# A change to a kernel

A Trainium2 kernel in raw Bass. Each change is traced through the code before it is run; then its result is given, and at the end why.

## The inputs

From the reference program:

~~~python
D_MODEL = 1024
BATCH = 1
SEQ = 256
DEPTH = 2
N_MIXERS = 2
N_RG_LAYERS = (DEPTH + 1) // 2
N_NSA_LAYERS = DEPTH // 2
RMS_EPS = 1e-6
D_FF = 4 * D_MODEL
D_RNN = D_MODEL
RG_BLOCKS = 4
RG_BLOCK_W = D_RNN // RG_BLOCKS
CONV_W = 4
RG_C = 8.0
N_HEADS = 16
HEAD_DIM = D_MODEL // N_HEADS
N_KV_GROUPS = 4
HEADS_PER_GROUP = N_HEADS // N_KV_GROUPS
CMP_LEN = 32
CMP_STRIDE = 16
CMP_RATIO = CMP_LEN // CMP_STRIDE
SLC_LEN = 64
N_SELECT = 16
WINDOW = 512
Q_BLOCK = 128
Q_COLS = N_HEADS * HEAD_DIM
KV_COLS = N_KV_GROUPS * HEAD_DIM
GATE_COLS = 3 * N_HEADS
NSA_IN_COLS = Q_COLS + 6 * KV_COLS + GATE_COLS
ALIBI_MAX = 8.0
NEG_INF = -1e30
FORCE_BONUS = 1e4
CHUNK = 64
N_A = DEPTH // 2
N_B = DEPTH - N_A
ALPHA = (2.0 * DEPTH) ** 0.25
BETA = (8.0 * DEPTH) ** -0.25
A_HEAD_DIM = 64
A_HEADS = D_MODEL // A_HEAD_DIM
LORA_W = 64
LORA_A = 64
LORA_G = 128
GN_EPS = 64e-5
B_HEAD_DIM = 64
B_HEADS = D_MODEL // (2 * B_HEAD_DIM)
SUBLN_EPS = 1e-5
REL_BUCKETS = 32
REL_MAX_DIST = 128
def setup_inputs(seed=0):
    out = dict(first_inputs(seed))
    for name, value in second_inputs(seed + 1).items():
        if name != "x":
            out[name + "_2"] = value
    return out
def setup_inputs(seed=0):
    import zlib
    import numpy as np
    out = dict(_drawn_inputs(seed))
    spreads = {}
    factors = {'norm_mix': 4.052,
     'norm_final': 2.861,
     'rg_b_a': 8.0,
     'rg_b_x': 8.0,
     'nsa_b_gate': 51.377,
     'nsa_pe_k': 60.474,
     'nsa_pe_v': 39.862,
     'a_w1_2': 5.345,
     'a_w2_2': 5.247,
     'a_a0_2': 6.697,
     'a_lnx_g_2': 16.612,
     'a_lnx_b_2': 44.118,
     'b_lam_2': 3.976,
     'b_subln_g_2': 5.523,
     'norm_ffn': 3.864}
    for name, (base, spread) in spreads.items():
        noise = np.random.default_rng([zlib.crc32(name.encode()), seed]).standard_normal(out[name].shape)
        drawn = base * np.exp(spread * noise) if base else spread * noise
        out[name] = __import__('jax').numpy.asarray(drawn.astype(out[name].dtype))
    for name, factor in factors.items():
        out[name] = (out[name] * factor).astype(out[name].dtype)
    return out
~~~

## The kernel

This version passes the check below. Parts that the changes do not touch are left out, as marked.

~~~python
import math
from contextlib import ExitStack
import concourse.bass as bass
import numpy as np
from concourse import mybir
P = 128
D = 1024
T = 256
NC = D // P
FF = 4 * D
TILE = 4096
RING = 3
# ... lines 13 to 20 left out
DH = 64
CMP_LEN, CMP_STRIDE = 32, 16
NCMP = T // CMP_STRIDE - 1
CH = 64
NT = T // CH
# ... lines 26 to 41 left out
_n, _order = 0, []
for _name in TILE_ORDER:
    if QUARTERS.get(_name, 4):
        SPLIT_AT[_name] = _n
        HIGH_SLOT[_name] = len(_order) % 2
        PAIR_BEFORE[_name] = _order[-2] if len(_order) > 1 else None
        _n += QUARTERS.get(_name, 4)
        _order.append(_name)
PARAM_COLS = [("conv_w", 32), ("conv_b", 8), ("b_a", 8), ("b_x", 8), ("lam", 8),
              ("b_gate", 1), ("pe", 2 * CMP_LEN), ("w2", 2 * DH),
              ("mu", 48), ("w0", 8), ("a0", 8), ("k_k", 8), ("k_a", 8), ("r_k", 8), ("lnx_g", 8), ("lnx_b", 8),
              ("da_lam", 4), ("subln_g", 1), ("rel_bias", 8), ("w_gate", 8 * 48)]
PARAM_AT, NPARAM = {}, 0
for _n, _w in PARAM_COLS:
    PARAM_AT[_n] = (NPARAM, _w)
# ... lines 57 to 63 stand in the diff
    NCONST += _w
ROW_AT = [0, 1, 2, 3, 4, 5, 7, 9, 11]
def slope(h):
    return 2.0 ** (-8.0 * (h + 1) / HEADS)
TURN, BANK, USE = {}, [], []
def _turns(name, n, first=None):
    TURN[name] = len(BANK)
    for i in range(n):
        b = (BANK[-1] + 1) % 8 if (first is None or i) and BANK else (first or 0)
        USE.append(BANK.count(b))
        BANK.append(b)
ACC, TR = {}, {}
def _norm_turns(i, order, transposes=True):
    ACC[i], TR[i] = {}, {}
    for j, half in enumerate(order):
        if j == 3 and transposes:
            for n in range(2):
                _turns(("tr", i, 0, n), 1, 4 + n)
                TR[i][(0, n)] = len(BANK) - 1
        _turns(("acc", i, half), 1, j)
        ACC[i][half] = len(BANK) - 1
# ... lines 85 to 96 left out
for _n, _w in [("rg_x0", 2), ("tv", 1), ("rg_x1", 2), (("rg_gates", 0), 4), (("rg_y", 0), 1), (("rg_gates", 1), 4),
               (("rg_y", 1), 1), (("rg_y", 2), 1), (("rg_y", 3), 1)]:
# ... lines 99 to 101 left out
for _n, _w in [("v", 2), ("c_in", 2), ("lam", 1), ("q", 4), ("c_hid", 1), ("gate", 1),
               ("c_k", 1), ("c_v", 2), ("gate_t", 1), ("c_score", 2), ("k", 2)]:
    _turns(_n, _w)
for _u in range(11):
    if _u == 2:
        _turns("c_pT", 2)
    if _u < 8:
        _turns(("score", _u), 4)
    if 2 <= _u <= 9:
        _turns(("pT", _u - 2), 4)
    if _u >= 3:
        _turns(("pv", _u - 3), 1)
_mixer_turns(1)
_mlp_turns(1)
for _n, _w in [("w_k", 4), ("w_h", 1), ("a_h", 1), ("g_h", 1), ("w_z", 4), ("a_z", 4), ("kk", 1), ("g_z", 4), ("kk_b", 4),
               ("w_r", 4), ("w_v", 4), ("bonus", 4), ("vt", 4), ("gram_b", 8), ("gram_l", 4), ("bt", 4),
               ("gram_k", 8), ("kt", 4)]:
    _turns(_n, _w)
for _l in range(1, LEVELS):
# ... lines 121 to 129 stand in the diff
for _n in [("bias", 0), ("bias", 1), ("bias", 2), ("da_q", 0), ("bias", 3), ("bias", 4), ("bias", 5), ("da_q", 1),
           ("da_k", 0), ("da_k", 1)]:
    _turns(_n, 1)
for _n, _w in [(("dscore", 0), 2), (("da_q", 2), 1), (("dscore", 1), 2), (("dpT", 0), 1), (("dpv", 0), 1),
               (("da_q", 3), 1), (("dscore", 2), 2), (("dpT", 1), 1), (("dpv", 1), 1), (("da_k", 2), 1),
               (("dscore", 3), 2), (("dpT", 2), 1), (("dpv", 2), 1), (("da_k", 3), 1)]:
    _turns(_n, _w)
for _k, _u in [("dscore", 4), ("dot", 0), ("dot", 1), ("dpT", 3), ("dpv", 3),
# ... lines 138 to 140 left out
    _turns((_k, _u), 2 if _k == "dscore" else 1, {"dscore": 2, "dpT": 4, "dpv": 5, "dot": 6 + _u % 2}[_k])
_mixer_turns(3)
_mlp_turns(3)
TURN_OF = {"rg_x0": ("rg_x0", 1), "rg_x1": ("rg_x1", 1), "rg_gates": (("rg_gates", 1), 3), "rg_y0": (("rg_y", 1), 0),
# ... lines 145 to 147 left out
           "rw_k0": ("w_k", 1), "rw_k1": ("w_k", 3), "rw_lora": ("g_z", 3), "rw_r0": ("w_r", 1), "rw_r1": ("w_r", 3),
# ... lines 149 to 151 left out
def build(nc, weights, params, consts, rows, heads, t5, x_in, out):
# ... lines 153 to 157 left out
    AX = mybir.AxisListType
    ctx = ExitStack()
    with ctx:
        def sb(name, shape, dt=f32):
            return ctx.enter_context(nc.sbuf_tensor(name, shape, dt))
        ring_at = (nc.sbuf_base + 31) // 32 * 32
        ring = sb("ring", [P, RING, TILE])
        work_at = (nc.sbuf_base + 31) // 32 * 32
        work = sb("work", [P, 17, NC * T])
        x = sb("x", [P, 2, D])
        par = sb("par", [P, NPARAM])
        con_at = (nc.sbuf_base + 31) // 32 * 32
# ... lines 170 to 176 stand in the diff
        tv_dram = nc.dram_tensor("t5_bias", [8, 384], f32, kind="Internal").ap()
        low = nc.alloc_sbuf_tensor_at("w_low", [P, RING, TILE], f32r, offset=ring_at)
        high = over("w_high", 0, [P, 2, TILE])
        act_split = over("act_split", 4, [P, NC, 2, T])
        act_raw = work[:, 4:6, :].rearrange("p a f -> p (a f)").rearrange("p (c s t) -> p c s t", c=NC, s=2)
        JUNK, XN = 14, 15
# ... lines 183 to 185 left out
        up_split = over("up_split", 6, [P, 4, 2, T])
# ... lines 187 to 192 left out
        xc_split = over("xc_split", 9, [P, NC, 2, T])
# ... lines 194 to 205 left out
        gate_split = over("gate_split", 14, [P, 2, NC * 48])
# ... lines 207 to 212 left out
        SM_HSQ, SM_HR, SM_HEPS = 568, 584, 600
        SM_NLAM, SM_GSUB, SM_LAM, SM_BGATE, SM_SP = 560, 562, 564, 566, 568
        SM_HALF_A, SM_HALF_X = 624, 632
        RW_MIX_K, RW_MIX_W, RW_MIX_A, RW_MIX_G = 4, 5, 6, 7
# ... lines 217 to 223 stand in the diff
            return work[:, i, :].rearrange("p (c n t) -> p c n t", c=NC, n=NT)
        rw_y = units(RW_Y)
        rw_ar = work[:, 4:6, :].rearrange("p a f -> p (a f)").rearrange("p (c n a t) -> p c n a t", c=NC, n=NT, a=2)
        rw_gk = work[:, 2:4, :].rearrange("p a f -> p (a f)").rearrange("p (c n t) -> p c n t", c=NC, n=NT)
        rw_gb = work[:, 8:10, :].rearrange("p a f -> p (a f)").rearrange("p (c n t) -> p c n t", c=NC, n=NT)
        rw_s = work[:, RW_X, 0:512].rearrange("p (c i) -> p c i", c=NC)
        rw_g = work[:, RW_X, 512:1024].rearrange("p (c i) -> p c i", c=NC)
        rw_u = work[:, RW_X, 1024:1536].rearrange("p (c i) -> p c i", c=NC)
        head_rstd = small[0:16, 0:T]
# ... lines 233 to 244 left out
        def sig(name):
            if name not in sems:
                sems[name] = ctx.enter_context(nc.semaphore(name))
            return sems[name]
        ln_eps, gn_eps = nst[:, 18:19], nst[:, 38:39]
        slot_full = [sig(f"slot_full{i}") for i in range(RING)]
        bank_filled = sig("bank_filled")
# ... lines 252 to 255 left out
        def col(name, i=0, n=1):
            at, w = PARAM_AT[name]
            return par[:, at + i:at + i + n]
        def cst(name, parts=slice(0, P)):
            at, w = CONST_AT[name]
            return con[parts, at:at + w]
        def buf(i, n=1):
            return work[:, i:i + n, :].rearrange("p a f -> p (a f)")
        def chunks(i):
            return work[:, i, :].rearrange("p (c t) -> p c t", c=NC)
        def view(ap, pattern):
            return bass.AP(ap.tensor, ap.offset, [list(ap.ap[0])] + [list(d) for d in pattern])
        def bank(q, n=512):
            return psum[:, BANK[q], 0:n]
        def bank2(q, a=2):
            return psum[:, BANK[q], :].rearrange("p (a t) -> p a t", a=a)
        def half(i):
            return slice(64 * i, 64 * i + 64)
        def xt(th, n):
            return x[:, th, 512 * n:512 * n + 512]
        def read_out(eng, q):
            eng.wait_ge(bank_taken[BANK[q]], USE[q] + 1)
        def tile_done(eng, name):
# ... lines 279 to 281 left out
            elif name[0:4] == "down":
# ... lines 283 to 285 left out
                else:
                    eng.wait_ge(bank_filled, ACC[2 * layer + 2][(1, 1)] + 1)
            elif name == "rw_lora":
                eng.wait_ge(bank_filled, TURN["g_z"] + 4)
# ... lines 290 to 292 left out
        class Count:
            def __init__(self, eng):
                self.eng, self.n, self.last = eng, {}, None
            def done(self, ins, name):
                self.n[name] = self.n.get(name, 0) + 1
                self.last = name
                ins.then_inc(sig(name), 1)
            def taken(self, ins, q):
                self.last = f"bank_taken{BANK[q]}"
                self.n[self.last] = USE[q] + 1
                ins.then_inc(bank_taken[BANK[q]], 1)
            def settle(self):
                self.eng.wait_ge(sig(self.last), self.n[self.last])
        block = ctx.enter_context(nc.Block())
        @block.sync
        def _(sp):
# ... lines 309 to 314 left out
            sp.dma_start(cst("ident"), consts[:, ident_at:ident_at + P]).then_inc(sig("ident_in"), 16)
# ... lines 316 to 333 left out
        def _(pe):
            mm = nc.tensor.matmul
            def open_bank(q):
                if USE[q]:
# ... lines 338 to 344 stand in the diff
                return ring[:, n % RING, :]
            def split_tile(name):
                return high[:, HIGH_SLOT[name], :], low[:, TILE_AT[name] % RING, :]
            def quarter_in(name, quarter):
                pe.wait_ge(weights_split, SPLIT_AT[name] + quarter + 1)
            def acts_in(norm, k):
                if k % 4 == 0:
                    for th in range(2):
                        read_out(pe, TR[norm][(th, k // 4)])
            def product(out, w_hi, w_lo, x_hi, x_lo, start, stop):
                mm(out, w_hi, x_hi, start=start, stop=False)
                mm(out, w_hi, x_lo, start=False, stop=False)
                return mm(out, w_lo, x_hi, start=False, stop=stop)
            def norm(i, th, warm=0, halves=(0, 1)):
                for n in halves:
                    q = TR[i][(th, n)]
                    open_bank(q)
                    if n == 0:
                        idle(q, warm)
                    pe.wait_ge(sig("normed"), 4 * i + 2 * th + n + 1)
                    for c in range(4):
                        at = 512 * n + P * c
                        src = x[:, th, at:at + P] if i >= 4 else buf(XN)[:, th * D + at:th * D + at + P]
                        last = nc.tensor.transpose(bank(q)[:, P * c:P * c + P], src, cst("ident"))
                    last.then_inc(bank_filled, 1)
            def project(name, q, src, ready=None, warm=0, beside=None, ms=range(4), second=None):
                turns = [q, second or q + 1]
                w_hi, w_lo = split_tile(name)
# ... lines 373 to 403 left out
            def project_tokens(name, turns, src, ready=None, beside=None):
                w_hi, w_lo = split_tile(name)
# ... lines 406 to 420 left out
            def project_out(name, i, src, ready=None, halves=(0, 1)):
                def front(th, k):
                    if (th, k) == (1, 5):
                        norm(i, 0)
                for n in halves:
                    project_tokens(f"{name}{n}", [ACC[i][(th, n)] for th in range(2)], src,
                                   ready if n == 0 else None, front if n else None)
            def first_half(ready):
                def once(th, k):
                    if th == 0:
                        ready(k)
                return once
            def mlp(layer, warm):
# ... lines 434 to 456 left out
                for b in range(FBLOCKS):
                    name = f"up{layer}_{b}"
                    if b:
                        w_hi, w_lo = split_tile(name)
# ... lines 461 to 471 left out
                    w_hi, w_lo = split_tile(name)
# ... lines 473 to 525 left out
            def gate_blocks(i):
                w_hi, w_lo = split_tile("rg_gates")
# ... lines 528 to 725 left out
            def head_sums(q0, src, ready=None, counts=None):
                for i in range(4):
                    q = q0 + i
                    if ready:
                        pe.wait_ge(sig(ready), counts[i])
                    open_bank(q)
                    mm(bank(q), cst("mean_head"), src[:, i * 512:i * 512 + 512],
                       start=True, stop=True).then_inc(bank_filled, 1)
            def head_rows(q, src, ready, counts):
                open_bank(q)
                for c in range(NC):
                    if c % 2 == 0:
                        pe.wait_ge(sig(ready), counts[c // 2])
                    last = mm(psum[0:16, BANK[q], 0:T], cst("head")[:, 14 - 2 * c:30 - 2 * c], src[:, c, :],
                              start=(c == 0), stop=(c == NC - 1))
                last.then_inc(bank_filled, 1)
            def head_spread(q0):
                for c in range(NC):
                    q = q0 + c // 2
                    if c % 2 == 0:
                        open_bank(q)
                    last = mm(bank2(q)[:, c % 2, :], spread[:, c * P:c * P + P], head_rstd, start=True, stop=True)
                    if c % 2:
                        last.then_inc(bank_filled, 1)
            def per_unit(q, c0, fn, width):
                open_bank(q)
                for c in range(c0, c0 + 512 // (NT * width)):
                    for tc in range(NT):
                        for hf in range(2):
                            at = ((c - c0) * NT + tc) * width
                            lhsT, rhs = fn(half(hf), c, tc)
                            last = mm(psum[half(hf), BANK[q], at:at + width], lhsT, rhs, start=True, stop=True)
                last.then_inc(bank_filled, 1)
# ... lines 759 to 768 left out
            lora_up(TURN["w_h"], w, 0, 64, slice(0, 64), chunks(RW_MIX_W), 2)
            lora_up(TURN["a_h"], w, 512, 64, slice(64, 128), chunks(RW_MIX_A), 3)
            lora_up(TURN["g_h"], w, 1024, 128, slice(0, 128), chunks(RW_MIX_G), 4)
            lora_down(TURN["w_z"], w, 2048, slice(0, 64), lora_h[0:64, 0, :], TURN["w_h"])
            lora_down(TURN["a_z"], w, 2048, slice(64, 128), lora_h[64:128, 0, :], TURN["a_h"])
            head_rows(TURN["kk"], chunks(RW_TMP), "kk_sq", [1, 1, 2, 2])
            lora_down(TURN["g_z"], w, 3072, slice(0, 128), lora_h[:, 1, :], TURN["g_h"])
            pe.wait_ge(sig("spread_in"), 16)
            pe.wait_ge(sig("kk_rstd"), 1)
            head_spread(TURN["kk_b"])
# ... lines 779 to 782 left out
                if k % 2 == 0:
                    pe.wait_ge(sig("v_split"), k // 2 + 1)
            project("rw_r0", TURN["w_r"], act_split, r_in)
            project("rw_r1", TURN["w_r"] + 2, act_split)
# ... lines 787 to 797 stand in the diff
                    chunks(RW_B)[hf, c, tc * CH:tc * CH + CH],
                    rw_ar[hf, c, tc, :, :].rearrange("p a t -> p (a t)")), 2 * CH)
            for i in range(4):
                per_unit(TURN["gram_l"] + i, 2 * i, lambda hf, c, tc: (
                    rw_ar[hf, c, tc, 0, :], chunks(RW_B)[hf, c, tc * CH:tc * CH + CH]), CH)
            for i in range(4):
                per_unit(TURN["bt"] + i, 2 * i, swap(chunks(RW_B)), CH)
            for c in range(NC):
                per_unit(TURN["gram_k"] + c, c, lambda hf, c, tc: (
                    chunks(RW_K)[hf, c, tc * CH:tc * CH + CH],
                    rw_ar[hf, c, tc, :, :].rearrange("p a t -> p (a t)")), 2 * CH)
            for i in range(4):
                per_unit(TURN["kt"] + i, 2 * i, swap(chunks(RW_K)), CH)
            def merged(q, l, c0, fn, a):
                for c in (c0, c0 + 1):
                    for tc in range(NT):
                        for hf in range(2):
                            at = 256 * a + ((c - c0) * NT + tc) * 32
                            lhsT, rhs = fn(half(hf), c, tc)
# ... lines 817 to 821 left out
            for l in range(1, LEVELS):
                for i in range(4):
# ... lines 824 to 828 left out
                    per_unit(TURN[("inv_t", l)] + i, 2 * i, lambda hf, c, tc: (
                        units(RW_LM)[hf, c, tc, :], units(RW_X)[hf, c, tc, :]), CH)
                if l == 1:
                    pe.wait_ge(sig("inv_first"), 2)
                for i in range(4):
                    read_out(pe, TURN[("inv_t", l)] + i)
                    q = TURN[("inv_xy", l)] + i
                    open_bank(q)
                    if l < LEVELS - 1:
                        merged(q, l, 2 * i, lambda hf, c, tc: (
                            rw_y[hf, c, tc, :], units(RW_T1)[hf, c, tc, :]), 0)
                    merged(q, l, 2 * i, lambda hf, c, tc: (
                        units(RW_T1)[hf, c, tc, :], rw_y[hf, c, tc, :]), 1).then_inc(bank_filled, 1)
            for i in range(4):
                read_out(pe, TURN[("inv_xy", LEVELS - 1)] + i)
                read_out(pe, TURN["vt"] + i)
                read_out(pe, TURN["bt"] + i)
# ... lines 846 to 853 stand in the diff
                    for c in range(NC):
                        for i, term in enumerate(terms):
                            for hf in range(2):
                                lhsT, rhs = term(half(hf), c)
                                last = mm(psum[half(hf), BANK[q], c * CH:c * CH + CH], lhsT, rhs,
                                          start=(first and i == 0 and c == 0), stop=(final and i == len(terms) - 1),
# ... lines 860 to 891 stand in the diff
            project_tokens("da_v1", [v + 2, v + 3], act_split)
            def beside_queries(step):
                at = {2: 0, 7: 1, 12: 2, 18: 3, 23: 4, 28: 5}
                if step in at:
# ... lines 896 to 898 left out
                    q = TURN[("bias", i)]
                    open_bank(q)
                    mm(bank(q), cst("flip"), buf(11, 2)[:, 512 * i:512 * i + 512],
                       start=True, stop=True).then_inc(bank_filled, 1)
            def da_scores(u):
                read_out(pe, TURN[("da_q", u // 2)])
                read_out(pe, TURN[("da_k", u // 2)])
                for sub in range(2):
                    q = TURN[("dscore", u)] + sub
                    open_bank(q)
                    mm(bank(q)[:, 0:P], chunks(DA_Q)[half(sub), u, 0:P], chunks(DA_K)[half(sub), u, 0:P],
# ... lines 910 to 921 left out
            def da_values(u):
# ... lines 923 to 931 left out
                mm(bank(q)[:, P:T], da_pT[:, u % 2, T:T + P], v1, start=False, stop=True).then_inc(bank_filled, 1)
# ... lines 933 to 946 left out
            def out_chunk(k):
                w_hi, w_lo = split_tile("da_o0")
# ... lines 949 to 1003 left out
        def _(act):
# ... lines 1005 to 1007 left out
            def filled(q):
                act.wait_ge(bank_filled, q + 1)
            def split(name, quarters=range(4)):
                n = TILE_AT[name]
                for quarter in quarters:
                    if n == 0:
                        act.wait_ge(sig(f"first_tile{quarter}"), 16)
                    elif quarter == 0:
                        act.wait_ge(slot_full[n % RING], 16 * (n // RING + (1 if n % RING else 0)))
                        if PAIR_BEFORE[name]:
                            tile_done(act, PAIR_BEFORE[name])
                    f = slice(1024 * quarter, 1024 * quarter + 1024)
                    A(high[:, HIGH_SLOT[name], f], ring[:, n % RING, f], ACT.Copy).then_inc(weights_high, 1)
# ... lines 1021 to 1042 left out
            def norm(i, next_tile=None):
# ... lines 1044 to 1081 left out
            def mlp(layer, next_tile):
# ... lines 1083 to 1097 left out
                for b in range(1, FBLOCKS):
                    for m in range(4):
# ... lines 1100 to 1104 left out
                        A(up_split[:, m, 0, :], up_sq[:, m, :], ACT.Copy).then_inc(sig("up_high"), 1)
# ... lines 1106 to 1109 left out
            def values_high(dst, src, i, ready, name):
                act.wait_ge(sig(ready), i + 1)
                done(A(dst[:, 2 * i:2 * i + 2, 0, :], src[:, 2 * i:2 * i + 2, 1, :], ACT.Copy), name)
# ... lines 1113 to 1119 left out
            def conv_in(i):
# ... lines 1121 to 1123 left out
                for m in range(2):
                    c = 2 * i + m
                    ins = A(chunks(RG_XC)[:, c, :], bank2(q)[:, m, :], ACT.Identity, scale=col("conv_w", 24 + c),
                            bias=col("conv_b", c))
# ... lines 1128 to 1150 left out
            def gates_in(i):
                for blk in (2 * i, 2 * i + 1):
                    for g, (dst, bias) in enumerate(((RG_R, "b_a"), (RG_I, "b_x"))):
                        q = TURN[("rg_gates", i)] + 2 * (blk % 2) + g
                        filled(q)
                        for m in range(2):
                            c = 2 * blk + m
                            ins = A(chunks(dst)[:, c, :], bank2(q)[:, m, :], ACT.Tanh, scale=0.5,
                                    bias=small[:, (SM_HALF_A if g == 0 else SM_HALF_X) + c:][:, 0:1])
# ... lines 1160 to 1231 left out
            taken(A(gate_rows, psum[0:48, BANK[q], 0:T], ACT.Tanh, scale=0.5,
                    bias=small[0:48, SM_BGATE:SM_BGATE + 1]), q)
# ... lines 1234 to 1330 left out
            for i in range(4):
                q = TURN["w_v"] + i
                taken(A(chunks(RW_V)[:, 2 * i:2 * i + 2, :], bank2(q), ACT.Copy), q)
            act.wait_ge(sig("decayed"), 4)
            for name, dst in (("vt", RW_VT), ("bt", RW_BT), ("kt", RW_KT)):
                for i in range(4):
                    q = TURN[name] + i
                    filled(q)
                    taken(A(buf(dst)[:, i * 512:i * 512 + 512], bank(q), ACT.Copy), q)
            for l in range(1, LEVELS):
                for i in range(4):
                    q = TURN[("inv_t", l)] + i
# ... lines 1343 to 1371 stand in the diff
            split("da_v1")
            def feature_major(name, dst, i, scale=1.0):
                q = TURN[(name, i)]
                filled(q)
                taken(A(chunks(dst)[:, 2 * i:2 * i + 2, :], bank2(q), ACT.Copy, scale=scale), q)
            for i in range(4):
                q = TURN["da_v"] + i
                filled(q)
                taken(A(da_v[:, i % 2, (i // 2) * 512:(i // 2) * 512 + 512], bank(q), ACT.Copy), q)
                if i % 2:
                    split("da_q0" if i == 1 else "da_k0")
            def probs(u):
                for sub in range(2):
                    read_out(act, TURN[("dscore", u)] + sub)
                    for th in range(2):
                        s = da_s[:, u % 4, sub, P * th:P + T * th]
                        at = (u % 4) * 4 + sub * 2 + th
                        ins = A(s, s, ACT.Exp, scale=-1.0, bias=small[:, SM_MAX + at:SM_MAX + at + 1],
# ... lines 1390 to 1397 left out
            def head_normed(u):
# ... lines 1399 to 1410 left out
                for th in range(2):
                    ins = A(da_heads[:, u, th, :], bank(q)[:, th * P:th * P + P], ACT.Copy,
                            scale=small[:, SM_HR + 2 * u + th:SM_HR + 2 * u + th + 1])
# ... lines 1414 to 1469 left out
        def _(dve):
# ... lines 1471 to 1473 left out
            def filled(q):
                dve.wait_ge(bank_filled, q + 1)
            def step(ins):
                done(ins, "vector_step")
            def split(name, quarters=range(4)):
                n = TILE_AT[name]
                for quarter in quarters:
                    dve.wait_ge(weights_high, SPLIT_AT[name] + quarter + 1)
                    f = slice(1024 * quarter, 1024 * quarter + 1024)
                    V.tensor_tensor(low[:, n % RING, f], ring[:, n % RING, f],
                                    high[:, HIGH_SLOT[name], f].bitcast(f32), ALU.subtract).then_inc(weights_split, 1)
# ... lines 1485 to 1530 left out
            def norm(i, next_tile=None):
                if i == 0:
                    dve.wait_ge(sig("first_row_in"), 16)
                    stats(i, 0)
                    apply(i, 0)
                    stats(i, 1)
                    apply(i, 1)
                    for th in range(2):
                        for n in range(2):
                            acts_low(i, th, n)
                        split(next_tile, [th])
                    split(next_tile, [2, 3])
                    return
                order = sorted(ACC[i], key=lambda tn: ACC[i][tn])
                for th, n in order[0:2]:
                    add_in(i, th, n)
                if next_tile:
                    split(next_tile)
                if order[2] == (0, 1):
                    add_in(i, 0, 1)
                dve.wait_ge(sig("rows_in"), 16 * i)
                stats(i, 0)
                apply(i, 0)
                if order[2] == (1, 0):
                    add_in(i, 1, 0)
                if i not in (4, 8):
                    acts_low(i, 0, 0)
                    acts_low(i, 0, 1)
                add_in(i, 1, 1)
                stats(i, 1)
                apply(i, 1)
                if i % 2:
                    split(f"down{i // 2}_0", [0, 1])
                if i not in (4, 8):
                    acts_low(i, 1, 0)
                    acts_low(i, 1, 1)
            def mlp(layer, next_tile):
# ... lines 1568 to 1584 left out
                for b in range(1, FBLOCKS):
                    for m in range(4):
# ... lines 1587 to 1593 left out
                        V.tensor_tensor(up_split[:, m, 1, :], up_sq[:, m, :], up_split[:, m, 0, :].bitcast(f32),
                                        ALU.subtract).then_inc(sig("up_split"), 1)
# ... lines 1596 to 1599 left out
            def values_low(dst, src, i, ready, name):
                dve.wait_ge(sig(ready), i + 1)
                c = slice(2 * i, 2 * i + 2)
                done(V.tensor_tensor(dst[:, c, 1, :], src[:, c, 1, :], dst[:, c, 0, :].bitcast(f32), ALU.subtract), name)
# ... lines 1604 to 1720 left out
            for kv in range(2):
                read_out(dve, TURN["c_in"] + kv)
                for c in range(2):
                    src = view(c_in[:, kv, c, :], [[1, CMP_LEN], [CMP_STRIDE, NCMP]])
# ... lines 1725 to 1807 left out
            for j in range(12):
# ... lines 1809 to 1812 left out
                if j >= 4:
                    q = TURN[("pv", j - 4)]
                    dve.wait_ge(sig("heads_high"), j - 3)
# ... lines 1816 to 1937 left out
            done(V.tensor_tensor(units_of(RW_X), units_of(RW_X), eye, ALU.add), "inv_first")
            for c in range(NC):
                q = TURN["gram_k"] + c
                filled(q)
                taken(V.tensor_tensor(rw_gk[:, c, :, :], bank2(q, NT), gram_mask, ALU.mult), q)
            step(V.tensor_tensor(y_u, gb_u[:, :, 0, :], view(cst("inv_mask"), [[0, 32], [1, CH]]), ALU.mult))
            settle()
            done(V.tensor_tensor(y_u, y_u, eye, ALU.add), "inv_first")
            settle()
            def merge_in(dst, q, l, a):
# ... lines 1948 to 1950 left out
                return V.tensor_tensor(cols, cols, got, ALU.add)
            for l in range(1, LEVELS):
                for i in range(4):
                    q = TURN[("inv_xy", l)] + i
                    filled(q)
                    if l < LEVELS - 1:
# ... lines 1957 to 1966 stand in the diff
                        taken(V.tensor_tensor(s, s, bank(q), ALU.add), q)
                    else:
                        taken(V.tensor_copy(s, bank(q)), q)
                    settle()
# ... lines 1971 to 2006 stand in the diff
            def bias_in(i):
                q = TURN[("bias", i)]
                filled(q)
                taken(V.tensor_copy(buf(9, 2)[:, 512 * i:512 * i + 512], bank(q)), q)
# ... lines 2011 to 2017 left out
            for i in range(6):
                read_out(dve, TURN[("bias", i)])
# ... lines 2020 to 2023 left out
            step(V.tensor_scalar(small[:, SM_GSUB:SM_GSUB + 1], col("subln_g"), 1.0 - LAMBDA_INIT, None, ALU.mult))
# ... lines 2025 to 2091 left out
        def _(pool):
# ... lines 2093 to 2102 left out
            def step(ins):
                done(ins, "pool_step")
                settle()
# ... lines 2106 to 2127 left out
            for u in range(16):
                if u % 2 == 0:
                    pool.wait_ge(sig("factors"), u // 2 + 1)
                for th in range(2):
# ... lines 2132 to 2134 left out
                    nc.gpsimd.tensor_tensor(s, s, view(small[:, at:at + 2], [[1, 2], [0, nk]]),
                                            ALU.mult).then_inc(sig("probs_scaled"), 1)
            next_rows(4)
            pool.dma_start(spread[:, :], heads).then_inc(sig("spread_in"), 16)
            gb_u = work[:, 8:10, :].rearrange("p a f -> p (a f)").rearrange("p (u a t) -> p u a t", a=2, t=CH)
            lm = work[:, RW_LM, :].rearrange("p (u t) -> p u t", t=CH)
            pool.wait_ge(sig("inv_first"), 1)
            for l in range(1, LEVELS):
                m = cst("inv_mask")[:, l * CH:l * CH + CH]
                for i in range(4):
                    if l > 1:
                        pool.wait_ge(bank_filled, TURN[("inv_t", l - 1)] + i + 1)
# ... lines 2147 to 2153 stand in the diff
                src = bass.AP(tv_dram.tensor, off, [[1, P], [384, 8], [1, n]])
                pool.dma_start(da_flipped[:, :, at:at + n], src).then_inc(sig("bias_in"), 16)
            next_rows(7)
            next_rows(8)
def _tiles(w):
# ... lines 2159 to 2167 left out
def _pad(a, w):
    out = np.zeros((P, w), np.float32)
# ... lines 2170 to 2173 left out
def _consts():
# ... lines 2175 to 2180 left out
    bias = np.zeros((P, 2, 2, 8, NCMP))
    for hf in range(2):
        for th in range(2):
            for j in range(8):
                dd = p + P * th - (n * CMP_STRIDE + CMP_LEN - 1)[None, :]
                bias[:, hf, th, j] = np.where(dd >= 0, -slope((2 * (j // 4) + hf) * 4 + j % 4) * dd, -MASKED)
    c["cmp_bias"] = bias.reshape(P, -1)
# ... lines 2188 to 2190 left out
    c["mean_head"] = np.kron(np.eye(2), np.full((DH, DH), 1.0 / DH))
    c["head"] = np.where(np.arange(30)[None, :] - 14 == p // DH, 1.0, 0.0)
    c["seg"] = np.broadcast_to(np.arange(T) % CH != 0, (P, T))
    s, t = (p % CH), np.arange(CH)[None, :]
    c["gram_mask"] = np.concatenate([s < t, s <= t], 1)
    c["inv_mask"] = np.concatenate([(s < t) & (s >> (l + 1) == t >> (l + 1)) & (s >> l != t >> l)
                                    for l in range(LEVELS)], 1)
# ... lines 2198 to 2203 stand in the diff
    large = 8 + (np.log(nf / np.float32(8)) / np.float32(math.log(16.0)) * np.float32(8)).astype(np.int32)
    bucket = np.where(rel > 0, 16, 0) + np.where(a < 8, a, np.minimum(large, 15))
    t5 = (np.arange(32)[:, None] == bucket[None, :]).astype(np.float32)
    return np.concatenate([np.asarray(c[name], np.float32).reshape(P, w) for name, w in CONST_COLS], 1), t5
def _weights(i):
# ... lines 2209 to 2216 left out
    order = np.concatenate([np.arange(h * DH, h * DH + DH) for h in _head_order()])
# ... lines 2218 to 2220 left out
    w1 = np.stack([i["nsa_w1_k"][0], i["nsa_w1_v"][0]]).reshape(2, CMP_LEN, DH, DH)
# ... lines 2222 to 2276 left out
~~~

## The check

Each version is built for the chip and then run in the instruction-level simulator with its race detector on. The run must end, and the outputs must be finite and agree with the reference within bounds. A version can fail by a data race, a semaphore race, a deadlock, NaN or inf, wrong values, a read of memory that it has not written, or a refusal by the build. The simulator fills memory that was never written with NaN and refuses most reads of bytes that still belong to an earlier tile.

## Change 1, to the kernel above

~~~diff
--- before.py
+++ after.py
@@ -57,7 +57,7 @@
     NPARAM += _w
 CONST_COLS = [("dist", T), ("cmp_bias", 2 * 2 * 8 * NCMP), ("cmp_valid", 2), ("ident", P), ("mean_d", P),
               ("mean_head", P), ("head", 30), ("seg", T), ("gram_mask", 2 * CH), ("inv_mask", LEVELS * CH),
-              ("inv_mask0", CH), ("diag", CH), ("flip", P)]
+              ("inv_mask0", CH), ("diag", CH), ("flip", P), ("center", CH)]
 CONST_AT, NCONST = {}, 0
 for _n, _w in CONST_COLS:
     CONST_AT[_n] = (NCONST, _w)
@@ -121,9 +121,14 @@
     _turns(("inv_t", _l), 4)
     _turns(("inv_xy", _l), 4)
 for _t in range(NT):
-    _turns(("wkv", _t), 4 if _t < NT - 1 else 3)
-for _n, _w in [("gn_m", 4), ("gn_v", 1), ("gn_b", 4)]:
-    _turns(_n, _w)
+    _turns(("wkv_g", _t), 1, 0)
+    _turns(("wkv_u", _t), 1, 1)
+    if _t:
+        _turns(("wkv_turned", _t - 1), 1, 2)
+    if _t < NT - 1:
+        _turns(("wkv_s", _t), 1, 3)
+    _turns(("wkv_y", _t), 1, 4 + _t)
+_turns(("wkv_turned", NT - 1), 1, 2)
 _mixer_turns(2)
 _mlp_turns(2)
 _turns("da_v", 4)
@@ -170,7 +175,7 @@
         con = sb("con", [P, NCONST])
         small = sb("small", [P, 640])
         nst = sb("nst", [P, 20 * 2 * NORMS])
-        zeros = sb("zeros", [P, P], bf16)
+        zeros = sb("zeros", [P, 2], bf16)
         def over(name, i, shape):
             return nc.alloc_sbuf_tensor_at(name, shape, f32r, offset=work_at + 4 * NC * T * i)
         psum = ctx.enter_context(nc.psum_tensor("psum", [P, 8, 512], f32))
@@ -217,7 +222,10 @@
         RW_X8, RW_XX, RW_K, RW_KK, RW_SIG, RW_B, RW_G, RW_R, RW_TMP = 8, 9, 10, 11, 12, 13, 14, 15, 16
         RW_V, RW_VT, RW_P, RW_LC = 6, 7, 8, 9
         RW_X, RW_BT, RW_T1, RW_KT, RW_LM, RW_Y = 11, 12, 10, 16, 15, 13
-        RW_YO, RW_TMP2 = 10, 15
+        y_parts = [over("y_split_a", 10, [P, 4, 2, T]), over("y_split_b", 15, [P, 4, 2, T])]
+        y_raws = [work[:, i, :].rearrange("p (c s t) -> p c s t", c=4, s=2) for i in (10, 15)]
+        y_norm = work[:, RW_X, 1536:2048].rearrange("p (c i) -> p c i", c=NC)
+        y_var = small[:, 256:288].rearrange("p (n c) -> p n c", n=NT)
         v_split = over("v_split", 6, [P, NC, 2, T])
         v_raw = work[:, 6:8, :].rearrange("p a f -> p (a f)").rearrange("p (c s t) -> p c s t", c=NC, s=2)
         def units(i):
@@ -338,7 +346,7 @@
                     pe.wait_ge(bank_taken[BANK[q]], USE[q])
             def idle(q, n):
                 for _ in range(n):
-                    mm(bank(q), zeros[:, :], view(zeros[:, 0:1], [[0, 512]]), start=True, stop=True)
+                    mm(bank(q), view(zeros[:, 0:1], [[0, P]]), view(zeros[:, 0:1], [[0, 512]]), start=True, stop=True)
             def whole_tile(name):
                 n = TILE_AT[name]
                 pe.wait_ge(slot_full[n % RING], 16 * (n // RING + (1 if n % RING else 0)))
@@ -787,11 +795,11 @@
             project("rw_v0", TURN["w_v"], v_split, v_in)
             project("rw_v1", TURN["w_v"] + 2, v_split)
             head_sums(TURN["bonus"], buf(RW_TMP), "rk_prod", [1, 1, 1, 1])
-            def swap(src):
-                return lambda hf, c, tc: (src[hf, c, tc * CH:tc * CH + CH], cst("diag")[hf, :])
+            def swap(src, by="diag"):
+                return lambda hf, c, tc: (src[hf, c, tc * CH:tc * CH + CH], cst(by)[hf, :])
             for i in range(4):
                 read_out(pe, TURN["w_v"] + i)
-                per_unit(TURN["vt"] + i, 2 * i, swap(chunks(RW_V)), CH)
+                per_unit(TURN["vt"] + i, 2 * i, swap(chunks(RW_V), "center"), CH)
             pe.wait_ge(sig("decayed"), 4)
             for c in range(NC):
                 per_unit(TURN["gram_b"] + c, c, lambda hf, c, tc: (
@@ -846,8 +854,17 @@
                 read_out(pe, TURN["kt"] + i)
             for c in range(NC):
                 read_out(pe, TURN["gram_k"] + c)
+            def turn_heads(tc):
+                q = TURN[("wkv_turned", tc)]
+                open_bank(q)
+                read_out(pe, TURN[("wkv_y", tc)])
+                for c in range(NC):
+                    for hf in range(2):
+                        last = mm(psum[half(hf), BANK[q], c * CH:c * CH + CH], y_norm[half(hf), c, :],
+                                  cst("diag")[half(hf), :], start=True, stop=True)
+                last.then_inc(bank_filled, 1)
             for tc in range(NT):
-                q = TURN[("wkv", tc)]
+                q = TURN[("wkv_g", tc)]
                 def heads(q, terms, first=True, final=True):
                     if first:
                         open_bank(q)
@@ -860,32 +877,45 @@
                                           skip_group_check=True)
                     if final:
                         last.then_inc(bank_filled, 1)
-                state, y = q + 2, q + 3 if tc < NT - 1 else q + 2
+                u, y = TURN[("wkv_u", tc)], TURN[("wkv_y", tc)]
+                if tc < NT - 1:
+                    state = TURN[("wkv_s", tc)]
                 heads(q, [lambda hf, c: (rw_gk[hf, c, tc, 0:CH], units(RW_VT)[hf, c, tc, :])], True, tc == 0)
-                heads(y, [lambda hf, c: (units(RW_VT)[hf, c, tc, :], rw_gk[hf, c, tc, CH:2 * CH])], True, False)
+                heads(y, [lambda hf, c: (rw_gk[hf, c, tc, CH:2 * CH], units(RW_VT)[hf, c, tc, :])], True, False)
                 if tc:
                     pe.wait_ge(sig("state_next"), tc)
                     heads(q, [lambda hf, c: (rw_ar[hf, c, tc, 0, :], rw_s[hf, c, :])], False, True)
-                    heads(y, [lambda hf, c: (rw_s[hf, c, :], rw_ar[hf, c, tc, 1, :])], False, False)
+                    heads(y, [lambda hf, c: (rw_ar[hf, c, tc, 1, :], rw_s[hf, c, :])], False, False)
                 read_out(pe, q)
-                heads(q + 1, [lambda hf, c: (rw_y[hf, c, tc, :], rw_g[hf, c, :])])
+                heads(u, [lambda hf, c: (rw_y[hf, c, tc, :], rw_g[hf, c, :])])
                 if tc < NT - 1:
                     heads(state, [lambda hf, c: (units(RW_KT)[hf, c, tc, :], units(RW_VT)[hf, c, tc, :])], True, False)
-                read_out(pe, q + 1)
+                if tc:
+                    turn_heads(tc - 1)
+                read_out(pe, u)
                 if tc < NT - 1:
                     heads(state, [lambda hf, c: (units(RW_BT)[hf, c, tc, :], rw_u[hf, c, :])], False, True)
-                heads(y, [lambda hf, c: (rw_u[hf, c, :], rw_gb[hf, c, tc, CH:2 * CH])], False, True)
-            read_out(pe, TURN[("wkv", NT - 1)] + 2)
-            head_sums(TURN["gn_m"], buf(RW_YO))
-            head_rows(TURN["gn_v"], chunks(RW_TMP2), "gn_sq", [1, 2, 3, 4])
-            open_bank(TURN["gn_b"])
-            idle(TURN["gn_b"], 8)
-            pe.wait_ge(sig("gn_rstd"), 1)
-            head_spread(TURN["gn_b"])
-            def y_in(k):
-                if k % 2 == 0:
-                    pe.wait_ge(sig("y_split"), k // 2 + 1)
-            project_out("rw_o", 5, act_split, first_half(y_in))
+                heads(y, [lambda hf, c: (rw_gb[hf, c, tc, CH:2 * CH], rw_u[hf, c, :])], False, True)
+            for n in range(2):
+                w_hi, w_lo = split_tile(f"rw_o{n}")
+                for th in range(2):
+                    q, t = ACC[5][(th, n)], slice(P * th, P * th + P)
+                    open_bank(q)
+                    for k in range(NC):
+                        if th == 0 and k % 2 == 0:
+                            quarter_in(f"rw_o{n}", k // 2)
+                        if n == 0 and k % 4 == 0:
+                            pe.wait_ge(sig("y_split"), 4 * th + 3 + k // 4)
+                        f = slice(k * 512, k * 512 + 512)
+                        src = y_parts[k // 4]
+                        mm(bank(q), src[:, k % 4, 0, t], w_hi[:, f], start=(k == 0), stop=False)
+                        mm(bank(q), src[:, k % 4, 0, t], w_lo[:, f], start=False, stop=False)
+                        last = mm(bank(q), src[:, k % 4, 1, t], w_hi[:, f], start=False, stop=(k == NC - 1))
+                        if (n, th, k) == (0, 0, 4):
+                            turn_heads(NT - 1)
+                        if (n, th, k) == (1, 1, 5):
+                            norm(5, 0)
+                    last.then_inc(bank_filled, 1)
             mlp(2, 2)
             v = TURN["da_v"]
             project_tokens("da_v0", [v, v + 1], act_split, first_values(6), second_norm(6))
@@ -1343,29 +1373,29 @@
                     filled(q)
                     taken(A(buf(RW_T1)[:, i * 512:i * 512 + 512], bank(q), ACT.Copy), q)
                 if l < 5:
-                    split("rw_o0", [l - 1])
+                    split("rw_o0" if l < 3 else "rw_o1", [0, 1] if l % 2 else [2, 3])
+            def heads_high(tc):
+                for i in range(2):
+                    act.wait_ge(sig("y_raw"), 2 * tc + i + 1)
+                    t = slice(tc * CH, tc * CH + CH)
+                    done(A(y_parts[i][:, :, 0, t], y_raws[i][:, :, 1, t], ACT.Copy), "y_high")
             for tc in range(NT):
-                q = TURN[("wkv", tc)]
+                q = TURN[("wkv_g", tc)]
                 filled(q)
                 taken(A(rw_g.rearrange("p c i -> p (c i)"), bank(q), ACT.Copy), q)
-                filled(q + 1)
-                taken(A(rw_u.rearrange("p c i -> p (c i)"), bank(q + 1), ACT.Copy), q + 1)
-                y = q + 3 if tc < NT - 1 else q + 2
-                filled(y)
-                taken(A(chunks(RW_YO)[:, :, tc * CH:tc * CH + CH],
-                       bank(y).rearrange("p (c i) -> p c i", c=NC), ACT.Copy), y)
-            for i in range(4):
-                s = slice(i * 512, i * 512 + 512)
-                read_out(act, TURN["gn_m"] + i)
-                done(A(buf(RW_TMP2)[:, s], buf(RW_YO)[:, s], ACT.Square), "gn_sq")
-            q = TURN["gn_v"]
-            filled(q)
-            taken(A(head_rstd, psum[0:16, BANK[q], 0:T], ACT.Ln, scale=1.0 / DH, bias=gn_eps[0:16, :]), q)
-            settle()
-            done(A(head_rstd, head_rstd, ACT.Exp, scale=-0.5), "gn_rstd")
-            for i in range(4):
-                values_high(act_split, act_raw, i, "y_raw", "y_high")
-            split("rw_o1")
+                q = TURN[("wkv_u", tc)]
+                filled(q)
+                taken(A(rw_u.rearrange("p c i -> p (c i)"), bank(q), ACT.Copy), q)
+                q = TURN[("wkv_y", tc)]
+                filled(q)
+                done(A(y_norm.rearrange("p c i -> p (c i)"), bank(q), ACT.Square), "gn_sq")
+                if tc:
+                    heads_high(tc - 1)
+                act.wait_ge(sig("gn_var"), tc + 1)
+                done(A(y_var[:, tc, :], y_var[:, tc, :], ACT.Ln, scale=1.0 / DH, bias=gn_eps), "gn_log")
+                settle()
+                done(A(y_var[:, tc, :], y_var[:, tc, :], ACT.Exp, scale=-0.5), "gn_rstd")
+            heads_high(NT - 1)
             norm(5, "up2_0")
             mlp(2, "da_v0")
             norm(6)
@@ -1957,10 +1987,35 @@
                         step(merge_in(units_of(RW_X)[:, 8 * i:8 * i + 8, :], q, l, 0))
                     taken(merge_in(y_u[:, 8 * i:8 * i + 8, :], q, l, 1), q)
                 if l < LEVELS - 1:
-                    split("rw_o0", [l - 1])
+                    split("rw_o0" if l < 3 else "rw_o1", [0, 1] if l % 2 else [2, 3])
+                    for c in (2 * l - 2, 2 * l - 1):
+                        v, g = chunks(RW_V)[:, c, :], chunks(RW_G)[:, c, :]
+                        read_out(dve, TURN["g_z"] + c // 2)
+                        step(V.scalar_tensor_tensor(v, v, col("lnx_b", c), g, ALU.add, ALU.mult))
+                        settle()
+                        step(V.tensor_scalar(g, g, col("lnx_g", c), None, ALU.mult))
+            def heads_out(tc, i):
+                q = TURN[("wkv_turned", tc)]
+                c, t = slice(4 * i, 4 * i + 4), slice(tc * CH, tc * CH + CH)
+                raw = y_raws[i][:, :, 1, t]
+                if i == 0:
+                    filled(q)
+                ins = V.tensor_tensor(raw, bank2(q, NC)[:, c, :], chunks(RW_G)[:, c, t], ALU.mult)
+                if i:
+                    taken(ins, q)
+                else:
+                    step(ins)
+                settle()
+                done(V.tensor_tensor(raw, raw, chunks(RW_V)[:, c, t], ALU.add), "y_raw")
+            def heads_low(tc):
+                for i in range(2):
+                    dve.wait_ge(sig("y_high"), 2 * tc + i + 1)
+                    t = slice(tc * CH, tc * CH + CH)
+                    done(V.tensor_tensor(y_parts[i][:, :, 1, t], y_raws[i][:, :, 1, t],
+                                         y_parts[i][:, :, 0, t].bitcast(f32), ALU.subtract), "y_split")
             for tc in range(NT):
                 if tc < NT - 1:
-                    q = TURN[("wkv", tc)] + 2
+                    q = TURN[("wkv_s", tc)]
                     filled(q)
                     s = rw_s.rearrange("p c i -> p (c i)")
                     if tc:
@@ -1971,36 +2026,19 @@
                     done(V.tensor_tensor(rw_s, rw_s, view(rw_pc[:, :, tc:tc + 1], [[NT, NC], [0, CH]]), ALU.mult),
                          "state_next")
                     settle()
-                for c in (2 * tc, 2 * tc + 1):
-                    v, g = chunks(RW_V)[:, c, :], chunks(RW_G)[:, c, :]
-                    read_out(dve, TURN["g_z"] + c // 2)
-                    step(V.scalar_tensor_tensor(v, v, col("lnx_b", c), g, ALU.add, ALU.mult))
-                    settle()
-                    step(V.tensor_scalar(g, g, col("lnx_g", c), None, ALU.mult))
-            for i in range(4):
-                q = TURN["gn_m"] + i
-                filled(q)
-                y = buf(RW_YO)[:, 512 * i:512 * i + 512]
-                taken(V.tensor_tensor(y, y, bank(q), ALU.subtract), q)
-            for i in range(4):
-                y = buf(RW_YO)[:, 512 * i:512 * i + 512]
-                dve.wait_ge(sig("gn_sq"), i + 1)
-                step(V.tensor_tensor(y, y, buf(RW_G)[:, 512 * i:512 * i + 512], ALU.mult))
-            def gn_out(i):
-                q = TURN["gn_b"] + i
-                c = slice(2 * i, 2 * i + 2)
-                filled(q)
-                y = chunks(RW_YO)[:, c, :]
-                taken(V.tensor_tensor(y, y, bank2(q), ALU.mult), q)
-                settle()
-                done(V.tensor_tensor(act_raw[:, c, 1, :], y, chunks(RW_V)[:, c, :], ALU.add), "y_raw")
-            settle()
-            gn_out(0)
-            for i in range(4):
-                if i < 3:
-                    gn_out(i + 1)
-                values_low(act_split, act_raw, i, "y_high", "y_split")
-            split("rw_o1")
+                if tc:
+                    for i in range(2):
+                        heads_out(tc - 1, i)
+                dve.wait_ge(sig("gn_sq"), tc + 1)
+                done(V.tensor_reduce(y_var[:, tc, :], y_norm, AX.X, ALU.add), "gn_var")
+                if tc:
+                    heads_low(tc - 1)
+                q = TURN[("wkv_y", tc)]
+                dve.wait_ge(sig("gn_rstd"), tc + 1)
+                taken(V.tensor_tensor(y_norm, bank2(q, NC), view(y_var[:, tc, :], [[1, NC], [0, CH]]), ALU.mult), q)
+            for i in range(2):
+                heads_out(NT - 1, i)
+            heads_low(NT - 1)
             norm(5, "up2_0")
             mlp(2, "da_v0")
             norm(6)
@@ -2147,7 +2185,7 @@
                     u = slice(8 * i, 8 * i + 8)
                     nc.gpsimd.tensor_tensor(lm[:, u, :], gb_u[:, u, 0, :], view(m, [[0, 8], [1, CH]]),
                                             ALU.mult).then_inc(sig("inv_masked"), 1)
-            pool.wait_ge(bank_filled, TURN[("wkv", NT - 2)] + 4)
+            pool.wait_ge(bank_filled, TURN[("wkv_y", NT - 2)] + 1)
             load_rows(5)
             next_rows(6)
             for at, off, n in ((0, P, P), (P, 0, T)):
@@ -2198,6 +2236,7 @@
     c["inv_mask0"] = (s > t) & (s >> 1 == t >> 1)
     c["diag"] = s == t
     c["flip"] = np.eye(P)[::-1]
+    c["center"] = (s == t) - 1.0 / CH
     rel = np.arange(384) - 255
     a = np.abs(rel)
     nf = np.maximum(a, 1).astype(np.float32)
~~~

### Trace

**Step 1. Hunks in order.**
- `CONST_COLS` gains `("center", CH)`, 64 columns of `con`.
- Turns: `wkv` and `gn_*` become `wkv_g` (bank 0), `wkv_u` (1), `wkv_turned` (2), `wkv_s` (3) and `wkv_y` (4+t).
- `zeros` shrinks to two columns; `idle` reads one by a zero step.
- `y_parts`/`y_raws` go over work 10 and 15, `y_norm` at RW_X 1536:2048, `y_var` at small 256:288.
- PE: `swap` takes `center` for `vt`; y is token-major; `turn_heads` and an inlined rw_o projection are added.
- ACT: the splits of rw_o0 and rw_o1 move into the inverse loop; `heads_high`, `gn_sq`, `gn_log`, `gn_rstd` are added or reworked.
- DVE: the same split move; the lnx lines move in; `heads_out`, `heads_low`, `gn_var` are added.
- Pool waits on `wkv_y`; `_consts` gains `center`.

**Step 2. Does PE fill banks in turn order?** `bank_filled` is one counter, so turn q must be the (q+1)th fill. Turns at t=0: g, u, s, y. At t=1: g, u, turned 0, s, y. At t=3: g, u, turned 2, y, then turned 3. PE at tc=1 closes g after `state_next`, then u, then `turn_heads(0)`, then state, then y. At tc=3 it closes g, u, turned 2, y. `turn_heads(NT - 1)` fires at `(0, 0, 4)`, before `last.then_inc` of the first accumulator. These orders match.

**Step 3. Is each bank handed over once?** g and u are taken by ACT. s is taken by DVE. `wkv_turned` is read twice by DVE, and only `if i: taken(ins, q)` counts. `wkv_y` is read by ACT with `done(..., "gn_sq")` and then by DVE, which waits `gn_sq` and `gn_rstd` before its `taken`. ACT and DVE therefore never read that bank together, which matters because the Trainium skill's PSUM page makes even two reads by different engines in one bank and quadrant a collision. Every count is one per turn.

**Step 4. Can the wkv loop deadlock?** At tc=1, PE waits in `turn_heads(0)` for `wkv_y` 0 to be taken. DVE does that in trip 0 after ACT's Exp, which needs `gn_var` 1, which needs Square on y 0, already filled. DVE trip 1 first waits `wkv_s` 1, which follows `turn_heads(0)` on PE and waits for nothing in that trip of DVE. At tc=3 there is no s; DVE goes to `heads_out(2)`, filled before `read_out(pe, u)`. No cycle appears.

**Step 5. Do the `y_split` thresholds fit?** The increments are numbered 2·tc+i+1. For th=0 (chunks 0 and 1) the waits are 3 at k=0 and 4 at k=4; for th=1 they are 7 and 8. Number 4 is chunk 1, part b, and number 8 is chunk 3, part b. Chunk 3 needs `turn_heads(3)`, issued at (0,0,4), before the wait for 7. All of these increments come from DVE in order.

**Step 6. Is the arithmetic of the new norm right?** `center` is δ − 1/64 per 64-row head, so `vt` yields V with its mean over head features removed. The state, u and y are linear in that V along the same axis, so y comes out centred. `gn_sq` squares, the reduce over 64 columns gives the sum, and Ln with `scale=1.0 / DH` followed by Exp of −0.5 gives the reciprocal deviation. `turn_heads` multiplies y[t, i] by `diag`, returning feature-major data. `lnx_g` scales G, and (V + lnx_b)·G is added. With 64 tokens per chunk the shapes agree.

**Step 7. Do the lnx lines cover all channels?** `c in (2 * l - 2, 2 * l - 1)` for l=1..4 gives 0..7, provided LEVELS is 6, as ACT's `l < 5` and CH=64 suggest. PE's `vt` reads of RW_V precede the gram turns that DVE has already waited for. The write of g waits behind `settle()`. This place is sound.

**Step 8. Is `y_norm` overwritten early?** ACT's Square of chunk tc+1 waits `filled(y)` of tc+1, which PE closes after `turn_heads(tc)`. DVE's in-place product waits `gn_rstd`, which follows the reduce. That ordering closes it.

**Step 9. Where do the moved splits write?** The new line on both engines is `split("rw_o0" if l < 3 else "rw_o1", [0, 1] if l % 2 else [2, 3])`. By hand: l=1 rw_o0 quarters 0,1; l=2 rw_o0 2,3; l=3 rw_o1 0,1; l=4 rw_o1 2,3. Earlier, rw_o1 was split only after the wkv loop. ACT writes `high[:, HIGH_SLOT[name], f]`, and `high = over("w_high", 0, [P, 2, TILE])`. TILE is 4096 and a work row is 2048 floats, so slot 0 is work 0:2 and slot 1 is work 2:4.

But `rw_gk = work[:, 2:4, :]`. DVE fills it from `gram_k` before the l loop, and PE reads `rw_gk[hf, c, tc, 0:CH]` and `[CH:2 * CH]` in every wkv trip.

**Step 10. Which slot holds rw_o1?** `HIGH_SLOT[_name] = len(_order) % 2` alternates. TILE_ORDER is left out. The previous split sequence on both engines is rw_o0, rw_o1, then up2_0, and the `SPLIT_AT` counts follow the same order, so the two are neighbours in opposite slots. The passing kernel split all of rw_o0 during l=1..4 with `rw_gk` live; in slot 1 that would have destroyed `rw_gk`, so rw_o0 is in slot 0 and rw_o1 in slot 1. Both rows of `rw_gk` are thus overwritten by Wo high parts at l=3 and l=4, and no printed line writes `rw_gk` again.

**Step 11. Race, or ordered overwrite?** DVE's gram_k writes come before the second `inv_first`, by settles and queue order, and PE waits `inv_first` 2 before inv_xy 1. ACT reaches its l=3 split after waiting for the l=3 inv_t fills, so its write follows DVE's. On the other side, DVE's `split` waits `weights_high` for rw_o1 before later merges, and PE waits for the last `inv_xy` to be taken before wkv. The writes are therefore ordered before PE's reads. The pair wait `tile_done` concerns an earlier projection and does not protect `rw_gk`. A race report is not implied; stale grams are simply replaced.

**Step 12. What follows numerically?** In every chunk, the gk·V terms of g and y use output-projection weights instead of masked K-grams. The causal mask is lost. The values are finite weights, so g, u, y and the state stay finite; the normalisation then rescales a wrong y. The rw_o result and everything after it differ wholesale.

**Step 13. Remaining places.** The memset of `zeros`, the writers of nst column 38 on all partitions, and other users of small 256:288 are left out. Pool's wait on `wkv_y` NT−2 is a valid turn.

**Step 14. Weighing.** The certain fault is rw_o1's high half landing on live `rw_gk`, on every schedule and with ordered accesses. No earlier stop was found. The forecast is finite outputs that disagree with the reference.

Verdict before the run: it gives wrong values (chance of passing: 6 in 100).

### Result

The version read memory that it had not written, or went out of bounds.

~~~text
RuntimeError: Attempt to read data for sbuf tensor work (id: 7) accessed memory that's potentially conflicting with
  - w_high_50 (line 180, 
~~~

## Trying a fix

Steps 9 and 10 found the fault. The message, cut inside its `w_high_50` entry, names `work` and line 180: `high` slot 1 shares `work[:, 2:4, :]` with live `rw_gk`. The simulator refuses the read, so no wrong value emerges. The `rw_o1` split must follow the last `wkv_y` fill.

~~~diff
--- before.py
+++ after.py
@@ -1373,6 +1373,6 @@
                     filled(q)
                     taken(A(buf(RW_T1)[:, i * 512:i * 512 + 512], bank(q), ACT.Copy), q)
-                if l < 5:
-                    split("rw_o0" if l < 3 else "rw_o1", [0, 1] if l % 2 else [2, 3])
+                if l < 3:
+                    split("rw_o0", [0, 1] if l % 2 else [2, 3])
             def heads_high(tc):
                 for i in range(2):
@@ -1397,4 +1397,5 @@
                 done(A(y_var[:, tc, :], y_var[:, tc, :], ACT.Exp, scale=-0.5), "gn_rstd")
             heads_high(NT - 1)
+            split("rw_o1")
             norm(5, "up2_0")
             mlp(2, "da_v0")
@@ -1988,5 +1989,6 @@
                     taken(merge_in(y_u[:, 8 * i:8 * i + 8, :], q, l, 1), q)
                 if l < LEVELS - 1:
-                    split("rw_o0" if l < 3 else "rw_o1", [0, 1] if l % 2 else [2, 3])
+                    if l < 3:
+                        split("rw_o0", [0, 1] if l % 2 else [2, 3])
                     for c in (2 * l - 2, 2 * l - 1):
                         v, g = chunks(RW_V)[:, c, :], chunks(RW_G)[:, c, :]
@@ -2040,4 +2042,5 @@
                 heads_out(NT - 1, i)
             heads_low(NT - 1)
+            split("rw_o1")
             norm(5, "up2_0")
             mlp(2, "da_v0")
~~~

ACT passes `filled` on the last `wkv_y` before it writes slot 1, and that fill follows every `rw_gk` read on PE. Both engines keep the order rw_o0, rw_o1, up2_0, so the split counts hold. PE needs rw_o1 only at n=1, after `turn_heads(NT - 1)` and the th=0 and th=1 products of n=0, so no cycle arises. Left-out users of rows 10 and 15 or of `small` could hide a second fault; passing is likely. Chance of passing: 84 in 100.

The patched version passed the check.

The pass confirms that moving rw_o1's split cleared the refused read; the patched version was not run on a chip. It cures the overlap and keeps rw_o0's regrouping, but gives up splitting rw_o1 inside the inverse loop. "must follow the last `wkv_y` fill" is too strong: the `wkv_g` fill of chunk NT - 1 already follows PE's last `rw_gk` read. The hunks were not tested alone. `TILE_ORDER` is left out and the message is cut before it shows which view was read, so that rw_o1 has slot 1 and that the view is `rw_gk` are inferred from the printed code; the pass agrees with both.

## Why change 1 failed

The deciding rule comes from the check: most reads of bytes whose latest owner is another tensor are refused, even when semaphores order the accesses. Before the change, `split("rw_o1")` stood after the wkv work on both engines, which kept `rw_gk` whole until its last read.

A chip would be harmed (not run): the code orders the overwrite before PE's reads, so weights replace the grams.

The trace in hindsight. Steps 9 and 10 reached the real overlap. The wrong turn runs from step 11 to step 14: "A race report is not implied; stale grams are simply replaced", then "No earlier stop was found". The ordering found in step 11 holds, and no race was reported; it was assumed that ordered accesses run to the end and only the numbers suffer. But `rw_gk` is a view of `work`, while the write goes through a separate tensor made by `alloc_sbuf_tensor_at`, so the read is refused before any output is compared. "Stale" is also a wrong word: the grams were live, still to be read by PE in every wkv trip. Step 8 calls DVE's product in-place, but it reads y from the `wkv_y` bank and writes `y_norm`, which held the squares; the ordering found there still holds. Step 1 is wrong in a detail: only rw_o1's split moved into the inverse loop; rw_o0's was already there and only its quarters were regrouped, which the patched version keeps.

Step 12's wrong values describe a chip, not this check.

To carry over. When a weight split is moved earlier, compare its destination bytes with every view still to be read before it is written again. If the split writes those bytes through another tensor than the one the view belongs to, this simulator refuses most such reads even though semaphores order them, so forecast that before wrong values.
